# A change to a kernel

A Trainium2 kernel in raw Bass for eight cores. Each change is traced through the code before it is run; then its result is given, and at the end why.

## The inputs

From the reference program:

~~~python
D_MODEL = 1024
BATCH = 8
SEQ = 8192
DEPTH = 2
CHUNK = 128
GMLP_WIDTH = D_MODEL // 2
SGU_GROUPS = 4
SGU_GROUP_WIDTH = GMLP_WIDTH // SGU_GROUPS
DIFF_HEADS = 4
DIFF_HEAD_DIM = D_MODEL // 16
DIFF_QK_WIDTH = 2 * DIFF_HEADS * DIFF_HEAD_DIM
DIFF_V_WIDTH = DIFF_HEADS * 2 * DIFF_HEAD_DIM
ROPE_DIM = DIFF_HEAD_DIM // 4
ROPE_THETA = 500000.0
Q_BLOCK = 128
CONV_WIDTH = D_MODEL // 2
CONV_K = 3
N_BRANCHES = 3
BRANCH_WIDTH = 512
IN_WIDTH = 2 * GMLP_WIDTH + 2 * DIFF_QK_WIDTH + DIFF_V_WIDTH + 3 * CONV_WIDTH + N_BRANCHES * D_MODEL
D_FF = ((8 * D_MODEL // 3 + 255) // 256) * 256
ALPHA = (2 * DEPTH) ** 0.25
BETA = (8 * DEPTH) ** -0.25
EPS = 1e-5
MAX_POS_OFFSET = 4096
kernel_name = "hybrid_gmlp_diffattn_shortconv_deepnorm"
def setup_inputs(seed: int = 0) -> dict:
    key = jax.random.key(seed)
    ks = jax.random.split(key, 24)
    f32 = jnp.float32
    def nrm(k, shape, fan_in, scale=1.0):
        return jax.random.normal(k, shape, f32) * (scale * fan_in ** -0.5)
    def gain(k, shape):
        return 1.0 + 0.01 * jax.random.normal(k, shape, f32)
    def small(k, shape, s=0.01):
        return s * jax.random.normal(k, shape, f32)
    x = jax.random.normal(ks[0], (BATCH, SEQ, D_MODEL), f32)
    positions = (jax.random.randint(ks[1], (BATCH, 1), 0, MAX_POS_OFFSET, dtype=jnp.int32)
                 + jnp.arange(SEQ, dtype=jnp.int32)[None, :])
    return {
        "x": x,
        "positions": positions,
        "w_in": nrm(ks[2], (DEPTH, D_MODEL, IN_WIDTH), D_MODEL),
        "w_sgu": nrm(ks[3], (DEPTH, SGU_GROUPS, CHUNK, CHUNK), CHUNK),
        "b_sgu": gain(ks[4], (DEPTH, SGU_GROUPS, CHUNK)),
        "sgu_ln_g": gain(ks[5], (DEPTH, GMLP_WIDTH)),
        "sgu_ln_b": small(ks[6], (DEPTH, GMLP_WIDTH)),
        "lambda_q1": small(ks[7], (DEPTH, DIFF_HEAD_DIM), 0.1),
        "lambda_k1": small(ks[8], (DEPTH, DIFF_HEAD_DIM), 0.1),
        "lambda_q2": small(ks[9], (DEPTH, DIFF_HEAD_DIM), 0.1),
        "lambda_k2": small(ks[10], (DEPTH, DIFF_HEAD_DIM), 0.1),
        "subln_g": gain(ks[11], (DEPTH, 2 * DIFF_HEAD_DIM)),
        "conv_w": nrm(ks[12], (DEPTH, CONV_WIDTH, CONV_K), CONV_K),
        "w_branch": nrm(ks[13], (DEPTH, N_BRANCHES, BRANCH_WIDTH, D_MODEL), BRANCH_WIDTH),
        "w_o": nrm(ks[14], (DEPTH, D_MODEL, D_MODEL), D_MODEL, BETA),
        "ln1_g": gain(ks[15], (DEPTH, D_MODEL)),
        "ln1_b": small(ks[16], (DEPTH, D_MODEL)),
        "w_gate_up": nrm(ks[17], (DEPTH, D_MODEL, 2 * D_FF), D_MODEL),
        "w_down": nrm(ks[18], (DEPTH, D_FF, D_MODEL), D_FF, BETA),
        "ln2_g": gain(ks[19], (DEPTH, D_MODEL)),
        "ln2_b": small(ks[20], (DEPTH, D_MODEL)),
    }
~~~

## The kernel

This version passes the check below. Parts that the changes do not touch are left out, as marked.

~~~python
import contextlib
import math
import numpy as np
import concourse.bass as bass
import concourse.mybir as mybir
from concourse.bass_utils import run_bass_kernel_spmd
F32 = mybir.dt.float32
BF16 = mybir.dt.bfloat16
I32 = mybir.dt.int32
AF = mybir.ActivationFunctionType
ALU = mybir.AluOpType
AX = mybir.AxisListType
ENGS = ("pe", "act", "dve", "pool", "sp")
D = 1024
KC = 8
DEPTH = 2
TT = 512
DFF = 2816
NFF = 22
ALPHA = (2 * DEPTH) ** 0.25
EPS = 1e-5
ROPE_THETA = 500000.0
N_CORES = 8
BLK_LEN = [4096] * 8 + [4608] * 8 + [4096] * 2 + [4096] * 11 + [2816] * 8 + [2048]
NBLK = len(BLK_LEN)
BLK_OFF = [0]
for _x in BLK_LEN:
    BLK_OFF.append(BLK_OFF[-1] + _x)
WCOLS = BLK_OFF[-1]
SLOT = 4608
NSLOT = 3
NKV = 4
VW = 130
SM_L = 48
SM_LN1G, SM_LN1B, SM_LN2G, SM_LN2B, SM_SUBG, SM_CONV = 0, 8, 16, 24, 32, 33
SM_FS = 96
SM_TRI = 98
SM_ID = SM_TRI + 128
SM_WSG = SM_ID + 128
NSM = SM_WSG + DEPTH * 512
RW_L = 1920
RW_G, RW_B, RW_BS, RW_LAM, RW_SG = 0, 512, 1024, 1536, 1792
NRW = DEPTH * RW_L
MAGIC = 12582912.0
TWO_PI = 2.0 * math.pi
CW1 = 6.28125
CW2 = TWO_PI - CW1
PI_LO = 3.1415925
class Buf:
    __slots__ = ("name", "w", "r")
    def __init__(self, name=""):
        self.name = name
        self.w = {}
        self.r = {}
class Op:
    __slots__ = ("eng", "fn", "deps", "signals", "dma_key", "tok", "idx", "tag", "cost", "late", "table", "narrow")
class Prog:
    def __init__(self):
        self.ops = []
        self.dma_count = {}
        self.tag = ""
    def op(self, eng, fn, reads=(), writes=(), dma_key=None, cost=200, late=0, table="", narrow=False):
        o = Op()
        o.eng = eng
        o.fn = fn
        o.dma_key = dma_key
        o.signals = False
        o.tag = self.tag
        o.cost = cost
        o.late = late
        o.table = table
        o.narrow = narrow
        o.idx = len(self.ops)
        deps = set()
        for b in reads:
            deps.update(b.w.values())
        for b in writes:
            deps.update(b.w.values())
            deps.update(b.r.values())
        o.deps = deps
        key = ("dma", dma_key) if dma_key is not None else eng
        for b in reads:
            b.r[key] = o.idx
        for b in writes:
            b.w[key] = o.idx
        if dma_key is not None:
            n = self.dma_count.get(dma_key, 0) + 1
            self.dma_count[dma_key] = n
            o.tok = (("dma", dma_key), 16 * n)
        else:
            o.tok = None
        self.ops.append(o)
        if eng == "pe":
            self.last_pe = o.idx
        return o
    @staticmethod
    def _skip(p, o):
        return p.dma_key is None and o.dma_key is None and p.eng == "pe" and o.eng == "pe"
    def order(self):
        ops = self.ops
        n = len(ops)
        preds = [set(o.deps) for o in ops]
        last_pe = None
        last_key = {}
        runs = [[], []]
        kind = None
        for o in ops:
            if o.eng == "pe":
                if last_pe is not None:
                    preds[o.idx].add(last_pe)
                last_pe = o.idx
            if o.dma_key is not None:
                if o.dma_key in last_key:
                    preds[o.idx].add(last_key[o.dma_key])
                last_key[o.dma_key] = o.idx
            if o.table:
                k = o.table == "gelu"
                if k != kind:
                    runs = [runs[1], []]
                    kind = k
                preds[o.idx].update(runs[0])
                runs[1].append(o.idx)
        left = [len(p) for p in preds]
        succ = [[] for _ in ops]
        for i in range(n):
            for d in preds[i]:
                succ[d].append(i)
        ready = [0.0] * n
        free = {e: 0.0 for e in ENGS}
        soon = {e: [] for e in ENGS}
        later = {e: [] for e in ENGS}
        per = {e: [] for e in ENGS}
        table = ""
        wide = True
        wire = {e: 0.0 for e in ENGS}
        for o in ops:
            if left[o.idx] == 0:
                later[o.eng].append((0.0, o.idx))
        done = 0
        while done < n:
            best, be = None, None
            for e in ENGS:
                if soon[e]:
                    t = free[e]
                elif later[e]:
                    t = max(free[e], min(later[e])[0])
                else:
                    continue
                if best is None or t < best:
                    best, be = t, e
            keep = []
            for x in later[be]:
                if x[0] <= best:
                    soon[be].append(x[1])
                else:
                    keep.append(x)
            later[be] = keep
            i = min(soon[be])
            soon[be].remove(i)
            o = ops[i]
            per[be].append(o)
            c = o.cost
            if o.table and o.table != table:
                c += 1283
                table = o.table
            if be == "pe" and o.narrow == wide:
                c += 120
                wide = not o.narrow
            free[be] = best + c
            if o.dma_key is not None:
                wire[be] = max(wire[be], best + c) + o.late - 2000
                fin = wire[be] + 2000
            else:
                fin = best + c + o.late
            for j in succ[i]:
                p = ops[j]
                if i not in p.deps or (p.eng == be and o.dma_key is None):
                    r = best + c
                else:
                    r = fin + (150 if p.eng == "pe" else 95)
                if r > ready[j]:
                    ready[j] = r
                left[j] -= 1
                if left[j] == 0:
                    later[p.eng].append((ready[j], j))
            done += 1
        self.span = max(free.values())
        return per
    def resolve(self):
        ops = self.ops
        self.per = self.order()
        for o in ops:
            for d in o.deps:
                p = ops[d]
                if p.dma_key is None and not self._skip(p, o):
                    p.signals = True
        cnt = {e: 0 for e in ENGS}
        for e in ENGS:
            for o in self.per[e]:
                if o.dma_key is None and o.signals:
                    cnt[e] += 1
                    o.tok = (e, cnt[e])
        self.waits = [None] * len(ops)
        for e in ENGS:
            wd = {}
            for o in self.per[e]:
                need = {}
                for d in o.deps:
                    p = ops[d]
                    if self._skip(p, o) or p.tok is None:
                        continue
                    sk, v = p.tok
                    if v > need.get(sk, 0):
                        need[sk] = v
                ws = []
                for sk, v in need.items():
                    if v > wd.get(sk, 0):
                        wd[sk] = v
                        ws.append((sk, v))
                self.waits[o.idx] = ws
        return cnt
    def emit(self, nc, final_wait_tokens=()):
        self.resolve()
        sem_keys = list(ENGS) + [("dma", k) for k in self.dma_count]
        with contextlib.ExitStack() as st:
            sems = {}
            for k in sem_keys:
                nm = "s_" + (k if isinstance(k, str) else "d_" + str(k[1]))
                sems[k] = st.enter_context(nc.semaphore(nm))
            block = st.enter_context(nc.Block())
            per = self.per
            waits = self.waits
            def run(engine_name, eng):
                for o in per[engine_name]:
                    for s, v in waits[o.idx]:
                        eng.wait_ge(sems[s], v)
                    ins = o.fn(eng)
                    if o.dma_key is not None:
                        ins.then_inc(sems[("dma", o.dma_key)], 16)
                    elif o.signals:
                        ins.then_inc(sems[o.eng], 1)
                if engine_name == "sp":
                    for (s, v) in final_wait_tokens:
                        eng.wait_ge(sems[s], v)
            @block.tensor
            def _(e):
                run("pe", e)
            @block.scalar
            def _(e):
                run("act", e)
            @block.vector
            def _(e):
                run("dve", e)
            @block.gpsimd
            def _(e):
                run("pool", e)
            @block.sync
            def _(e):
                run("sp", e)
def build_program(S, lambda_inits):
    NT = S // TT
    NS = DEPTH * NT
    nc = bass.Bass("TRN2", target_bir_lowering=False)
    P = Prog()
    xT_d = nc.dram_tensor("xT", [D, S], F32, kind="ExternalInput").ap()
    pos_d = nc.dram_tensor("pos", [1, S], I32, kind="ExternalInput").ap()
    wst_d = nc.dram_tensor("wst", [DEPTH, 128, WCOLS], F32, kind="ExternalInput").ap()
    sm_d = nc.dram_tensor("sm", [128, NSM], F32, kind="ExternalInput").ap()
    rw_d = nc.dram_tensor("rw", [1, NRW], F32, kind="ExternalInput").ap()
    outT_d = nc.dram_tensor("outT", [D, S], F32, kind="ExternalOutput").ap()
    wbf_d = nc.dram_tensor("wbf", [DEPTH, 128, WCOLS], BF16, kind="Internal").ap()
    cs_d = nc.dram_tensor("cs", [128, 2, S], F32, kind="Internal").ap()
    kt_d = nc.dram_tensor("ktc", [DEPTH, 4, 128, S], BF16, kind="Internal").ap()
    qt_d = nc.dram_tensor("qtc", [2, 4, 128, TT], BF16, kind="Internal").ap()
    vv_d = nc.dram_tensor("vvc", [DEPTH, NT, 128, 4, 4 * VW], BF16, kind="Internal").ap()
    x1_d = nc.dram_tensor("x1f", [D, S], F32, kind="Internal").ap()
    x1b_d = nc.dram_tensor("x1b", [D, S], BF16, kind="Internal").ap()
# ... lines 278 to 282 left out
    with st:
        def sb(name, shape, dt):
            return st.enter_context(nc.sbuf_tensor(name, shape, dt))
        wring = sb("wring", [128, NSLOT, SLOT], BF16)
# ... lines 287 to 308 left out
        at = sb("at", [128, 2, 2, 128], F32)
# ... lines 310 to 313 left out
        NPG = 58
# ... lines 315 to 353 left out
        pp = [st.enter_context(nc.psum_tensor("pp%d" % i, [128, 1024], F32)) for i in range(4)]
# ... lines 355 to 364 left out
        pt_b = [Buf("pt%d" % i) for i in range(4)]
        at_b = [[Buf("at%d%d" % (i, k)) for k in range(2)] for i in range(2)]
        atq_b = [Buf("atq0"), Buf("atq1")]
        yn_b = [Buf("yn0"), Buf("yn1")]
# ... lines 369 to 385 left out
        def size(ap):
            k = 1
            for x in ap.shape[1:]:
                k *= x
            return k
        def whole(ap):
            k = 1
            for x in ap.shape:
                k *= x
            return k
        def dma(eng, out, in_, key, reads=(), writes=()):
            return P.op(eng, lambda e: e.dma_start(out=out, in_=in_), reads=reads, writes=writes, dma_key=key, cost=900 if eng == "pool" else 70, late=2000 + whole(out) * (4 if eng == "pool" and "w" in key else 2) // 330)
        def act(out, in_, func, reads, writes, scale=1.0, bias=None, accum=None):
            kw = {"scale": scale}
            if bias is not None:
                kw["bias"] = bias
            if accum is not None:
                kw["accum_out"] = accum
            tab = "gelu" if func == AF.Gelu else "ln" if func == AF.Ln else "exp" if func in (AF.Exp, AF.Tanh) else ""
            P.op("act", lambda e: e.activation(out=out, in_=in_, func=func, **kw), reads=reads, writes=writes,
                 cost=180 + 0.82 * size(out) + (190 if func == AF.Identity or accum is not None else 0), table=tab)
        def tt(eng, out, a, b, op, reads, writes):
            c = size(out)
            P.op(eng, lambda e: e.tensor_tensor(out=out, in0=a, in1=b, op=op), reads=reads, writes=writes,
                 cost=(600 if c < 8 else 100 + 2.3 * c) if eng == "pool" else 150 + 1.15 * c)
        def stt(out, a, scalar, b, op0, op1, reads, writes):
            P.op("dve", lambda e: e.scalar_tensor_tensor(out=out, in0=a, scalar=scalar, in1=b, op0=op0, op1=op1), reads=reads, writes=writes, cost=200 + size(out))
        def ts(out, a, s1, s2, op0, op1, reads, writes):
            c = 150 + 0.75 * size(out)
            if op1 is None:
                P.op("dve", lambda e: e.tensor_scalar(out=out, in0=a, scalar1=s1, scalar2=None, op0=op0), reads=reads, writes=writes, cost=c)
            else:
                P.op("dve", lambda e: e.tensor_scalar(out=out, in0=a, scalar1=s1, scalar2=s2, op0=op0, op1=op1), reads=reads, writes=writes, cost=c)
        def copy(eng, out, in_, reads, writes):
            P.op(eng, lambda e: e.tensor_copy(out=out, in_=in_), reads=reads, writes=writes, cost=150 + 0.6 * size(out))
        def recip(out, in_, reads, writes):
            P.op("dve", lambda e: e.reciprocal(out=out, in_=in_), reads=reads, writes=writes, cost=170)
        def fill(out, v, writes):
            P.op("dve", lambda e: e.memset(out, v), writes=writes, cost=200 + 0.5 * size(out))
        def mm(out, lhsT, rhs, start, stop, reads, bank, loose=False, narrow=False):
            c = (56 if narrow else 0.42 * size(out) + 2)
            if loose:
                P.op("pe", lambda e: e.matmul(out, lhsT=lhsT, rhs=rhs, start=start, stop=stop, skip_group_check=True), reads=reads, writes=[bank], cost=c, late=180)
            else:
                P.op("pe", lambda e: e.matmul(out, lhsT=lhsT, rhs=rhs, start=start, stop=stop), reads=reads, writes=[bank], cost=c, late=180, narrow=narrow)
        gp_state = {"i": 0}
        def gp_bank():
            i = gp_state["i"] % 2
            gp_state["i"] += 1
            return gb[i], gb_b[i]
        dma("sp", smt[:], sm_d[:, 0:SM_TRI], "c_sm", writes=[const_b])
        fill(cst[:], 0.0, [const_b])
        fill(cst[:, 0:1], 4.0 * EPS, [const_b])
        fill(cst[:, 8:10], -0.5, [const_b])
        fill(onesb[:], 1.0, [const_b])
        fill(carry[:], 0.0, [carry_b])
        fill(brow[:], 0.0, [const_b])
        fill(vst[:], 1.0, vst_b)
        RC = 1024
        tmpr = arena[:, 0:16, :].bitcast(F32).rearrange("p a c -> p (a c)")
        posi = arena[:, 16:20, :].bitcast(I32).rearrange("p a c -> p (a c)")
        rope_b = pg[0:20]
        def rope_chunk(r0):
            n = min(RC, S - r0)
            ang = tmpr[:, 0:n]
            kk = tmpr[:, RC:RC + n]
            yy = tmpr[:, 2 * RC:2 * RC + n]
            zz = tmpr[:, 3 * RC:3 * RC + n]
            tls = [csd_b[t] for t in range(r0 // TT, (r0 + n) // TT)]
            dma("sp", posi[:, 0:n], pos_d[:, r0:r0 + n].partition_broadcast(128), "c_p", writes=rope_b)
            copy("dve", ang, posi[:, 0:n], rope_b, rope_b)
            ts(ang, ang, smt[:, SM_FS:SM_FS + 1], None, ALU.mult, None, rope_b + [const_b], rope_b)
            ts(kk, ang, 1.0 / TWO_PI, MAGIC, ALU.mult, ALU.add, rope_b, rope_b)
            ts(kk, kk, -MAGIC, None, ALU.add, None, rope_b, rope_b)
            stt(yy, kk, -CW1, ang, ALU.mult, ALU.add, rope_b, rope_b)
            stt(yy, kk, -CW2, yy, ALU.mult, ALU.add, rope_b, rope_b)
            ts(zz, yy, PI_LO, -PI_LO, ALU.min, ALU.max, rope_b, rope_b)
            act(zz, zz, AF.Sin, rope_b, rope_b)
            dma("sp", cs_d[:, 1, r0:r0 + n], zz, "c_cs", reads=rope_b, writes=tls)
            ts(yy, yy, math.pi / 2, None, ALU.add, None, rope_b, rope_b)
            ts(kk, yy, math.pi, None, ALU.is_gt, None, rope_b, rope_b)
            stt(yy, kk, -TWO_PI, yy, ALU.mult, ALU.add, rope_b, rope_b)
            ts(ang, yy, PI_LO, -PI_LO, ALU.min, ALU.max, rope_b + tls, rope_b)
            act(ang, ang, AF.Sin, rope_b, rope_b)
            dma("sp", cs_d[:, 0, r0:r0 + n], ang, "c_cs", reads=rope_b, writes=tls)
        def setup():
# ... lines 472 to 483 left out
            for l in range(DEPTH):
# ... lines 485 to 505 left out
                act(lv[:, 386:388], lv[:, 384:386], AF.Exp, lb_, lb_)
                stt(cst[:, 1 + l:2 + l], lv[:, 387:388], -li, lv[:, 386:387], ALU.add, ALU.subtract, lb_, [const_b])
                ts(gsf[:, l, :], gsf[:, l, :], 1.0 - li, None, ALU.mult, None, [const_b], [const_b])
        def lt(s):
            return s // NT, s % NT
        def blocks_of(s):
            d = s - 1 if 0 <= s - 1 < NS else None
            i = s + 1 if 0 <= s + 1 < NS else None
            out = []
            if d is not None:
                out += [(lt(d)[0], b) for b in range(8, 18)]
            if i is not None:
                out += [(lt(i)[0], b) for b in (37, 2, 3, 0, 1, 4)]
            if d is not None:
                out += [(lt(d)[0], b) for b in range(18, 37)]
            if i is not None:
                out += [(lt(i)[0], b) for b in (5, 6, 7)]
            return out
# ... lines 524 to 528 left out
        for l_, b_ in wseq:
            if l_ == 0 and b_ not in cast_order:
                cast_order.append(b_)
        def cast_first(n):
            for b_ in cast_order[0:n]:
                src = slice(BLK_OFF[b_], BLK_OFF[b_ + 1])
                dma("pool", wbf_d[0, :, src], wst_d[0, :, src], "wc%d" % b_, writes=[wbf_b[0][b_]])
            del cast_order[0:n]
        def wblock(l, b):
            n = wst_["n"]
            wst_["n"] += 1
            assert wseq[n] == (l, b)
            while wst_["emitted"] <= min(n + NSLOT - 1, len(wseq) - 1):
                k = wst_["emitted"]
                l_, b_ = wseq[k]
                s_ = k % NSLOT
                src, slot = slice(BLK_OFF[b_], BLK_OFF[b_ + 1]), wring[:, s_, 0:BLK_LEN[b_]]
                dma("sp", slot, wbf_d[l_, :, src], "w%d" % s_, reads=[wbf_b[l_][b_]], writes=[wslot_b[s_]])
                wst_["emitted"] += 1
            return wring[:, n % NSLOT, :], wslot_b[n % NSLOT]
        def w8(l, b):
            wv, wb = wblock(l, b)
            return wv[:, 0:4096].rearrange("p (kc c) -> p kc c", kc=KC), wb
        bgq = []
        for l in range(1, DEPTH):
            for b in range(NBLK):
                for o0 in range(0, BLK_LEN[b], 1024):
                    bgq.append((l, b, BLK_OFF[b] + o0, min(1024, BLK_LEN[b] - o0)))
        bgn = {"i": 0}
        def background(upto):
            while bgn["i"] < min(upto, len(bgq)):
                l, b, c0, n = bgq[bgn["i"]]
                r = bgn["i"] % 4
                o = dma("pool", wbf_d[l, :, c0:c0 + n], wst_d[l, :, c0:c0 + n], "bg%d" % r, writes=[wbf_b[l][b], bgk_b[r]])
                o.deps.add(P.last_pe)
                bgn["i"] += 1
        bgk_b = [Buf("bgk%d" % i) for i in range(4)]
        steps = []
        for s in range(NS):
            l, t = lt(s)
            for c in range(4):
                for h in range(2):
                    for kb in range(t + 1):
                        diag = kb == t
                        steps.append((s, c, h, kb, 2 if diag and h == 0 else 4, kb == 0, diag))
        per_slot = [sum(1 for x in steps if x[0] == s) for s in range(NS)]
        qready = set()
        kvready = set()
        kvn = {"i": 0}
        tails = []
        def kvload(upto):
            while kvn["i"] <= min(upto, len(steps) - 1):
                i = kvn["i"]
                kvn["i"] += 1
                s, c, h, kb, nk, first, diag = steps[i]
                l = lt(s)[0]
                assert (l, kb) in kvready
                r = i % NKV
                dma("sp", kring[:, r, :], kt_d[l, c, :, kb * TT:(kb + 1) * TT], "kk%d" % r, reads=[ktd_b[l][kb]], writes=[kslot_b[r]])
                dma("sp", vring[:, r, :], vv_d[l, kb, :, c, :], "kv%d" % r, reads=[vvd_b[l][kb]], writes=[vslot_b[r]])
        def qk(i):
            s, c, h, kb, nk, first, diag = steps[i]
            assert s in qready
            r = i % NKV
            for half in range(nk // 2):
                for k2 in range(2):
                    kt = 2 * half + k2
                    for hh in range(2):
                        mm(pp[half][:, hh * 512 + k2 * 256:hh * 512 + k2 * 256 + 256],
                           kring[hh * 64:(hh + 1) * 64, r, kt * 128:(kt + 1) * 128],
                           q2[hh * 64:(hh + 1) * 64, s % 2, c, h * 256:(h + 1) * 256],
                           True, True, [kslot_b[r], q_b[s % 2]], sh_b[half], narrow=True)
            for half in range(nk // 2):
                p_ = (2 * i + half) % 4
                act(pt[:, p_, :], pp[half][:], AF.Exp, [sh_b[half]], [pt_b[p_]], scale=0.125)
                if diag and half == nk // 2 - 1:
                    v = pt[:, p_, :].rearrange("p (h a c) -> p h a c", h=2, a=4)[:, :, 0:4:3, :]
                    tt("dve", v, v, tri4[:], ALU.mult, [pt_b[p_], const_b], [pt_b[p_]])
        def pv(i):
            s, c, h, kb, nk, first, diag = steps[i]
            r = i % NKV
            todo = []
            for kt in range(nk):
                for hh in range(2):
                    for qs in range(2):
                        if diag and kt == nk - 1 and qs == 0:
                            continue
                        todo.append((kt, hh, qs))
            lastof = {}
            for k, (kt, hh, qs) in enumerate(todo):
                lastof[(hh, qs)] = k
            for k, (kt, hh, qs) in enumerate(todo):
                p_ = (2 * i + kt // 2) % 4
                o = hh * 512 + (kt % 2) * 256 + qs * 128
                mm(ob[qs][:, hh * 256:hh * 256 + 129], pt[:, p_, o:o + 128], vring[:, r, kt * VW:kt * VW + 129],
                   first and kt == 0 and hh == 0, diag and lastof[(hh, qs)] == k, [vslot_b[r], pt_b[p_]], ob_b[qs], loose=True)
        hd = {"n": 0}
        def post_head(i):
            s, c, h, kb, nk, first, diag = steps[i]
            l = lt(s)[0]
            n = hd["n"] % 2
            hd["n"] += 1
            tb = [tin_b[n]]
            for qs in range(2):
                rec = tin[:, n, 2 * qs:2 * qs + 2]
                recip(rec, ob[qs][:, 128:385:256], [ob_b[qs]], tb)
                ts(tin[:, n, 4 + qs:5 + qs], tin[:, n, 2 * qs + 1:2 * qs + 2], cst[:, 1 + l:2 + l], None, ALU.mult, None, tb + [const_b], tb)
                ts(at[:, n, qs, :], ob[qs][:, 0:128], tin[:, n, 2 * qs:2 * qs + 1], None, ALU.mult, None, tb + [ob_b[qs]], [at_b[n][qs]])
                stt(at[:, n, qs, :], ob[qs][:, 256:384], tin[:, n, 4 + qs:5 + qs], at[:, n, qs, :], ALU.mult, ALU.add, tb + [ob_b[qs], at_b[n][qs]], [at_b[n][qs]])
            for qs in range(2):
                act(atq[:, qs, :], at[:, n, qs, :], AF.Square, [at_b[n][qs]], [atq_b[qs], tin_b[n]], accum=tin[:, n, 6 + qs:7 + qs])
            ts(tin[:, n, 8:10], tin[:, n, 6:8], 1.0 / 128, EPS, ALU.mult, ALU.add, tb, tb)
            tt("pool", tin[:, n, 10:12], tin[:, n, 8:10], cst[:, 8:10], ALU.pow, tb + [const_b], tb)
            for qs in range(2):
                stt(yn[:, n, qs, :], at[:, n, qs, :], tin[:, n, 10 + qs:11 + qs], gsf[:, l, :], ALU.mult, ALU.mult, [at_b[n][qs], const_b] + tb, [yn_b[n]])
            tails.append([s, c, h, n, 0, 0.0])
        def tail(x):
            s, c, h, n = x[0:4]
            bk, bb = gp_bank()
            for qs in range(2):
                mm(bk[:, qs * 128:(qs + 1) * 128], yn[:, n, qs, :], idb[:], True, True, [yn_b[n], const_b], bb)
            act(yb_ap[s % 2][:, c, h * 256:(h + 1) * 256], bk[:, 0:256], AF.Copy, [bb], [yb_b[s % 2][c]])
        def age(steps_, mms):
            for x in tails:
                x[4] += steps_
                x[5] += mms
            while tails and (tails[0][4] >= 2 or tails[0][5] >= 32.0):
                tail(tails.pop(0))
        def flush_tails(s):
            while tails and tails[0][0] <= s:
                tail(tails.pop(0))
        def attn_step(i):
            s, c, h, kb, nk, first, diag = steps[i]
            if i == 0:
                kvload(2)
                qk(0)
            kvload(i + 3)
            if i + 1 < len(steps):
                qk(i + 1)
            age(1, 0.0)
            pv(i)
            if diag:
                post_head(i)
        def group(bk, bb, pairs, extra=()):
            n = len(pairs)
            for k, (lh, rh, rd) in enumerate(pairs):
                mm(bk, lh, rh, k == 0, k == n - 1, list(rd) + list(extra), bb)
        def xchunks(wv3, lo, xi, wb):
            return [(wv3[:, kc, lo:lo + 128], xb3[:, xi, kc, :], [xb_b[xi][kc], wb]) for kc in range(KC)]
        def ln_copies(oc, xi, sq_ap, sq_b):
            copy("dve", xb3[:, xi, oc, :], Bx[:, oc, :], [B_b[oc]], [xb_b[xi][oc]])
            act(sq_ap[:, oc, :], Bx[:, oc, :], AF.Square, [B_b[oc]], [sq_b[oc]])
        mean, rstd, msq = lnf_ap[:, 0, :], lnf_ap[:, 1, :], lnf_ap[:, 2, :]
        def ln_stats(xi, sq_ap, sq_b):
            bs, bsb = gp_bank()
            group(bs, bsb, [(onesb[:], xb3[:, xi, kc, :], [xb_b[xi][kc], const_b]) for kc in range(KC)])
            bq, bqb = gp_bank()
            group(bq, bqb, [(onesb[:], sq_ap[:, kc, :], [sq_b[kc], const_b]) for kc in range(KC)])
            ts(mean, bs, 1.0 / D, None, ALU.mult, None, [bsb], [lnf_b[0]])
            tt("dve", msq, mean, mean, ALU.mult, [lnf_b[0]], [lnf_b[2]])
            stt(msq, bq, 1.0 / D, msq, ALU.mult, ALU.subtract, [bqb, lnf_b[2]], [lnf_b[2]])
        def ln_rstd():
            act(rstd, msq, AF.Ln, [lnf_b[2], const_b], [lnf_b[1]], bias=cst[:, 0:1])
            act(rstd, rstd, AF.Exp, [lnf_b[1]], [lnf_b[1]], scale=-0.5)
        def ln_apply(kc, l, g_col, b_col, xi, dst):
# ... lines 694 to 702 left out
            else:
# ... lines 704 to 706 left out
                if l == DEPTH - 1:
                    out_toks.append(o.tok)
                else:
                    copy("dve", xb3[:, xi, kc, :], ostg_ap[:, r, :], [ostg_b[r]], [xb_b[xi][kc]])
        qt_v = qt_d.rearrange("a c (h g r) s -> a (c h) g r s", h=2, g=4)
        kt_v = kt_d.rearrange("l c (h g r) s -> l (c h) g r s", h=2, g=4)
        def plain_group(wv3, wb, g, xi, store):
            bk, bb = gp_bank()
            group(bk, bb, xchunks(wv3, g * 128, xi, wb))
            act(kst_ap[:, g, :], bk, AF.Copy, [bb], [kst_b[g]])
            store("act", g)
        def turn_group(wv3, wb, lo, xi, rt, rtb, ci):
            bk, bb = gp_bank()
            group(bk, bb, xchunks(wv3, lo, xi, wb))
            tt("dve", rt, bk, cst_t[:, ci, :], ALU.mult, [bb, cs_b], [rtb])
        def turn_add(r, store):
            tt("pool", kst_ap[:, 0, :], rt1_ap[:, r, :], rt2_ap[:, r, :], ALU.add, [rt1_b[r], rt2_b[r]], [kst_b[0]])
            store("sp", 0)
        def load_x(i):
            l, t = lt(i)
            xi = i % 3
            if l == 0:
                P.op("pool", lambda e: e.dma_start(out=xb3[:, xi, :, :], in_=xT_v[:, :, t * TT:(t + 1) * TT]), writes=xb_b[xi], dma_key="xb%d" % xi, cost=950, late=8000)
            else:
                dma("sp", xb3[:, xi, :, :], x1b_v[:, :, t * TT:(t + 1) * TT], "xl%d" % xi, reads=[x1bd_b[t]], writes=xb_b[xi])
            if t == 0:
                dma("sp", gbc[:], rw_d[:, l * RW_L:l * RW_L + 1024].rearrange("o (a c) -> o a c", a=2).partition_broadcast(128), "c_gb", writes=[gbc_b])
        def load_res(d, oc):
            l, t = lt(d)
            if l == 0:
                dma("sp", res[:, oc % 3, :], xT_v[:, oc, t * TT:(t + 1) * TT], "rs%d" % (oc % 3), writes=[res_b[oc % 3]])
            else:
                dma("sp", res[:, oc % 3, :], x1_v[:, oc, t * TT:(t + 1) * TT], "rs%d" % (oc % 3), reads=[x1d_b[t]], writes=[res_b[oc % 3]])
        def dense(s):
# ... lines 741 to 749 left out
            if d is not None:
# ... lines 751 to 757 left out
                for oc in range(8):
# ... lines 759 to 773 left out
                    tt("pool", mt_ap[:, 0, :], mt_ap[:, 0, :], mt_ap[:, 2, :], ALU.add, [mt_b[0], mt_b[2]], [mt_b[0]])
                    tt("pool", mg_ap[:, oc, :], mt_ap[:, 0, :], mt_ap[:, 1, :], ALU.add, [mt_b[0], mt_b[1]], [mg_b[oc]])
                P.tag = "w_o_ln1"
                for oc in range(8):
# ... lines 778 to 780 left out
                    group(bk, bb, [(wv3[:, kc, (oc % 4) * 128:(oc % 4 + 1) * 128], mg_ap[:, kc, :], [mg_b[kc], wb]) for kc in range(KC)])
                    stt(Bx[:, oc, :], res[:, oc % 3, :], 2.0 * ALPHA, bk, ALU.mult, ALU.add, [res_b[oc % 3], bb], [B_b[oc]])
                    if oc + 3 < 8:
                        load_res(d, oc + 3)
                    ln_copies(oc, xd, sq1_ap, sq1_b)
                    yield 8
            if i is not None:
                P.tag = "w_q"
                wv, wb = wblock(il, 37)
# ... lines 790 to 793 left out
                wv3, wb = w8(il, 2)
                def store_q(eng, g):
                    dma(eng, qt_v[ip, :, g], kst_ap[:, g, :], "qw%d" % g, reads=[kst_b[g]], writes=[qtd_b[ip]])
                def store_k(eng, g):
                    dma(eng, kt_v[il, :, g, :, it * TT:(it + 1) * TT], kst_ap[:, g, :], "kw%d" % g, reads=[kst_b[g]], writes=[ktd_b[il][it]])
                turn_group(wv3, wb, 0, xi, rt1_ap[:, 0, :], rt1_b[0], 0)
                turn_add(0, store_q)
# ... lines 801 to 804 left out
                dma("sp", q2[:, ip, :, :], qt_d[ip].rearrange("c p s -> p c s"), "ql%d" % ip, reads=[qtd_b[ip]], writes=[q_b[ip]])
                qready.add(i)
            if d is not None:
                P.tag = "ln1"
                ln_stats(xd, sq1_ap, sq1_b)
                yield 16
            todo1 = [lambda: ln_rstd()] + [(lambda kc: lambda: ln_apply(kc, dl, SM_LN1G, SM_LN1B, xd, None))(kc) for kc in range(8)] if d is not None else []
            if i is not None:
                P.tag = "w_k"
                wv3, wb = w8(il, 3)
# ... lines 815 to 821 left out
                todo1 = todo1[5:]
            if i is not None:
                P.tag = "cluster"
                wv3, wb = w8(il, 0)
                for sub in range(4):
# ... lines 827 to 830 left out
                    act(vtr, bk, AF.Gelu, [bb], vtb)
                    P.op("dve", (lambda r, vtr: lambda e: e.bn_stats(out=vtin[:, r, 0:6], in_=vtr))(r, vtr), reads=vtb, writes=vsb, cost=690)
                    P.op("dve", (lambda r: lambda e: e.bn_aggr(out=vtin[:, r, 6:8], in_=vtin[:, r, 0:6]))(r), reads=vsb, writes=vsb)
                    ts(vtin[:, r, 8:9], vtin[:, r, 7:8], EPS, None, ALU.add, None, vsb, vsb)
                    tt("pool", vtin[:, r, 9:10], vtin[:, r, 8:9], cst[:, 8:9], ALU.pow, vsb + [const_b], vsb)
                    stt(vtr, vtr, vtin[:, r, 6:7], gbc[:, 0, :], ALU.subtract, ALU.mult, vtb + vsb + [gbc_b], vtb)
                    stt(vb_ap[:, sub, :], vtr, vtin[:, r, 9:10], gbc[:, 1, :], ALU.mult, ALU.add, vtb + vsb + [gbc_b], [vb_b[sub]])
                wv3, wb = w8(il, 1)
                for j in range(4):
# ... lines 840 to 851 left out
                dma("sp", vv_d[il, it], vst[:].rearrange("p c a e -> p c (a e)"), "vw", reads=vst_b, writes=[vvd_b[il][it]])
                kvready.add((il, it))
                for g in range(4):
                    bk, bb = gp_bank()
# ... lines 856 to 863 left out
            if d is not None:
                P.tag = "ffn_gu"
                for jb in range(11):
                    wv3, wb = w8(dl, 18 + jb)
                    for jj in range(2):
                        j = 2 * jb + jj
                        r = j % 2
                        bk, bb = gp_bank()
                        group(bk, bb, xchunks(wv3, 2 * jj * 128, xd, wb))
                        act(th_ap[:, r, :], bk, AF.Tanh, [bb], [th_b[r]], scale=0.5)
                        stt(tg_ap[:, r, :], th_ap[:, r, :], 1.0, bk, ALU.add, ALU.mult, [th_b[r], bb], [tg_b[r], bb])
                        yield 8
                        bk, bb = gp_bank()
                        group(bk, bb, xchunks(wv3, (2 * jj + 1) * 128, xd, wb))
                        tt("dve", hm_ap[:, j, :], tg_ap[:, r, :], bk, ALU.mult, [tg_b[r], bb], [hm_b[j]])
                        yield 8
                P.tag = "down_ln2"
                for oc in range(8):
                    wv, wb = wblock(dl, 29 + oc)
                    wv3 = wv[:, 0:2816].rearrange("p (kc c) -> p kc c", kc=NFF)
                    bk, bb = gp_bank()
                    for kc in range(NFF):
                        mm(bk, wv3[:, kc, :], hm_ap[:, kc, :], kc == 0, kc == NFF - 1, [hm_b[kc], wb], bb)
                        if kc in (6, 14):
                            yield 8
                    stt(Bx[:, oc, :], Bx[:, oc, :], 2.0 * ALPHA, bk, ALU.mult, ALU.add, [B_b[oc], bb], [B_b[oc]])
                    ln_copies(oc, xd, sq2_ap, sq2_b)
                    yield 6
                if dl == DEPTH - 1:
                    dst = (outT_v, dt_, [])
                else:
                    dst = (x1_v, dt_, [x1d_b[dt_]])
                todo2 = [lambda: ln_stats(xd, sq2_ap, sq2_b), lambda: None, lambda: ln_rstd()]
                todo2 += [(lambda kc: lambda: ln_apply(kc, dl, SM_LN2G, SM_LN2B, xd, dst))(kc) for kc in range(8)]
                cost2 = [16] + [0] * 10
            else:
                todo2, cost2 = [], []
            if i is not None:
                P.tag = "w_conv"
                sml = il * SM_L
                for ci in range(12):
                    j, kind = ci // 3, ci % 3
                    if ci % 4 == 0:
                        wv3, wb = w8(il, 5 + ci // 4)
                    bk, bb = gp_bank()
                    group(bk, bb, xchunks(wv3, (ci % 4) * 128, xi, wb))
                    if kind == 0:
                        act(cgc_ap, bk, AF.Copy, [bb], [cgc_b])
                    elif kind == 1:
                        copy("pool", hcv[:, 0:2], carry[:, il, j, :], [carry_b], raw_b)
                        tt("dve", hcv[:, 2:514], cgc_ap, bk, ALU.mult, [cgc_b, bb], raw_b)
                        copy("pool", carry[:, il, j, :], hcv[:, 512:514], raw_b, [carry_b])
                        w0, w1, w2 = (smt[:, sml + SM_CONV + j * 3 + k:sml + SM_CONV + j * 3 + k + 1] for k in range(3))
                        ts(cacc_ap, hcv[:, 0:512], w0, None, ALU.mult, None, raw_b + [const_b], [cacc_b])
                        stt(cacc_ap, hcv[:, 1:513], w1, cacc_ap, ALU.mult, ALU.add, raw_b + [const_b, cacc_b], [cacc_b])
                        stt(cacc_ap, hcv[:, 2:514], w2, cacc_ap, ALU.mult, ALU.add, raw_b + [const_b, cacc_b], [cacc_b])
                    else:
                        tt("dve", yc_ap[ip][:, j, :], cacc_ap, bk, ALU.mult, [cacc_b, bb], [yc_b[ip][j]])
                    extra = 0
                    if todo2 and ci >= 1:
                        todo2.pop(0)()
                        extra = cost2.pop(0)
                    yield 8 + extra
            for f in todo2:
                f()
            if d is not None and dl < DEPTH - 1:
                dma("act", x1b_v[:, :, dt_ * TT:(dt_ + 1) * TT], xb3[:, xd, :, :], "x1b%d" % xd, reads=xb_b[xd], writes=[x1bd_b[dt_]])
            if not (i is not None):
                yield 16
        nstep = 0
        bg_lo = min(2, NT - 3)
        bg_steps = sum(per_slot[bg_lo:NT - 2])
        bg_lo_step = sum(per_slot[0:bg_lo])
# ... lines 937 to 944 left out
        for s in range(-1, NS + 1):
# ... lines 946 to 951 left out
            k = 0
            while live or rem_s:
                if rem_s and (not live or acc >= rem_d / rem_s):
                    rem_d -= acc
                    acc = 0.0
# ... lines 957 to 959 left out
                    if bg_lo <= s < NT - 2:
                        background(math.ceil(len(bgq) * (nstep - bg_lo_step) / bg_steps))
                    continue
                c = next(gen, None)
# ... lines 964 to 969 left out
                if s < 1:
                    cast_first(2)
                if early and s < 1 and k % 4 == 0:
                    early.pop(0)()
            while early and (s == 0 or len(early) > (S // RC) // 2):
                early.pop(0)()
        fin = {}
        for s_, v_ in out_toks:
            fin[s_] = max(fin.get(s_, 0), v_)
        P.emit(nc, final_wait_tokens=list(fin.items()))
    build_program.last_prog = P
    return nc, len(P.ops)
def _wstream(w_in, w_branch, w_o, w_gate_up, w_down):
    def fm(cols):
        K = cols.shape[0]
        return cols.reshape(K // 128, 128, cols.shape[1]).transpose(1, 0, 2).reshape(128, -1)
# ... lines 986 to 996 left out
    for j in range(4):
        for src in (cg, xc, bg):
            conv_cols.append(src[:, j * 128:(j + 1) * 128])
    conv = np.concatenate(conv_cols, axis=1)
    turned = [c * 128 + h * 64 + 16 * g + r for g in range(4) for c in range(4) for h in range(2) for r in range(16)]
# ... lines 1002 to 1017 left out
        parts.append(fm(np.concatenate(cols, axis=1)))
# ... lines 1019 to 1024 left out
def _const_tables():
    tri = (np.arange(128)[:, None] <= np.arange(128)[None, :]).astype(np.float32)
    fs = np.zeros((128,), np.float32)
    inv_freq = (np.float32(ROPE_THETA) ** (-np.arange(0, 16, 2, dtype=np.float32) / np.float32(16))).astype(np.float32)
    for p in range(128):
        r = p % 16
        fs[p] = -inv_freq[r] if r < 8 else inv_freq[r - 8]
    return tri, fs
# ... lines 1033 to 1059 left out
_CACHE = {}
# ... lines 1061 to 1064 left out
    key = S
    if key not in _CACHE:
# ... lines 1067 to 1078 left out
def kernel(**inputs):
    x = np.asarray(inputs["x"])
    B, S, _ = x.shape
    assert B == N_CORES
    return run_cores(inputs, N_CORES, S)
~~~

## The check

Each version is built for the chip and then run in the instruction-level simulator with its race detector on. The run must end, and the outputs must be finite and agree with the reference within bounds. A version can fail by a data race, a semaphore race, a deadlock, NaN or inf, wrong values, a read of memory that it has not written, or a refusal by the build. The simulator fills memory that was never written with NaN and refuses most reads of bytes that still belong to an earlier tile.

## Change 1, to the kernel above

~~~diff
--- before.py
+++ after.py
@@ -51,14 +51,15 @@
     def __init__(self, name=""):
         self.name = name
         self.w = {}
-        self.r = {}
+        self.r = []
 class Op:
-    __slots__ = ("eng", "fn", "deps", "signals", "dma_key", "tok", "idx", "tag", "cost", "late", "table", "narrow")
+    __slots__ = ("eng", "fn", "deps", "signals", "dma_key", "tok", "idx", "tag", "cost", "late", "table", "narrow", "unit")
 class Prog:
     def __init__(self):
         self.ops = []
         self.dma_count = {}
         self.tag = ""
+        self.unit = 0
     def op(self, eng, fn, reads=(), writes=(), dma_key=None, cost=200, late=0, table="", narrow=False):
         o = Op()
         o.eng = eng
@@ -70,17 +71,20 @@
         o.late = late
         o.table = table
         o.narrow = narrow
+        o.unit = self.unit if eng == "pe" else None
         o.idx = len(self.ops)
         deps = set()
         for b in reads:
             deps.update(b.w.values())
         for b in writes:
             deps.update(b.w.values())
-            deps.update(b.r.values())
+            deps.update(b.r)
+            b.r = []
         o.deps = deps
+        deps.discard(o.idx)
         key = ("dma", dma_key) if dma_key is not None else eng
         for b in reads:
-            b.r[key] = o.idx
+            b.r.append(o.idx)
         for b in writes:
             b.w[key] = o.idx
         if dma_key is not None:
@@ -100,15 +104,13 @@
         ops = self.ops
         n = len(ops)
         preds = [set(o.deps) for o in ops]
-        last_pe = None
         last_key = {}
         runs = [[], []]
         kind = None
+        units = {}
         for o in ops:
             if o.eng == "pe":
-                if last_pe is not None:
-                    preds[o.idx].add(last_pe)
-                last_pe = o.idx
+                units.setdefault(o.unit, []).append(o.idx)
             if o.dma_key is not None:
                 if o.dma_key in last_key:
                     preds[o.idx].add(last_key[o.dma_key])
@@ -120,11 +122,23 @@
                     kind = k
                 preds[o.idx].update(runs[0])
                 runs[1].append(o.idx)
-        left = [len(p) for p in preds]
+        jobs = []
+        job_of = [None] * n
+        for o in ops:
+            if o.eng != "pe":
+                job_of[o.idx] = len(jobs)
+                jobs.append([o.idx])
+            elif units[o.unit][0] == o.idx:
+                for i in units[o.unit]:
+                    job_of[i] = len(jobs)
+                jobs.append(units[o.unit])
+        left = [0] * len(jobs)
         succ = [[] for _ in ops]
         for i in range(n):
             for d in preds[i]:
-                succ[d].append(i)
+                if job_of[d] != job_of[i]:
+                    succ[d].append(i)
+                    left[job_of[i]] += 1
         ready = [0.0] * n
         free = {e: 0.0 for e in ENGS}
         soon = {e: [] for e in ENGS}
@@ -133,11 +147,11 @@
         table = ""
         wide = True
         wire = {e: 0.0 for e in ENGS}
-        for o in ops:
-            if left[o.idx] == 0:
-                later[o.eng].append((0.0, o.idx))
+        for j, job in enumerate(jobs):
+            if left[j] == 0:
+                later[ops[job[0]].eng].append((0.0, j))
         done = 0
-        while done < n:
+        while done < len(jobs):
             best, be = None, None
             for e in ENGS:
                 if soon[e]:
@@ -155,35 +169,44 @@
                 else:
                     keep.append(x)
             later[be] = keep
-            i = min(soon[be])
-            soon[be].remove(i)
-            o = ops[i]
-            per[be].append(o)
-            c = o.cost
-            if o.table and o.table != table:
-                c += 1283
-                table = o.table
-            if be == "pe" and o.narrow == wide:
-                c += 120
-                wide = not o.narrow
-            free[be] = best + c
-            if o.dma_key is not None:
-                wire[be] = max(wire[be], best + c) + o.late - 2000
-                fin = wire[be] + 2000
-            else:
-                fin = best + c + o.late
-            for j in succ[i]:
-                p = ops[j]
-                if i not in p.deps or (p.eng == be and o.dma_key is None):
-                    r = best + c
+            j = min(soon[be])
+            soon[be].remove(j)
+            done += 1
+            for i in jobs[j]:
+                o = ops[i]
+                per[be].append(o)
+                c = o.cost
+                if o.table and o.table != table:
+                    c += 1283
+                    table = o.table
+                if be == "pe":
+                    best = max(best, ready[i])
+                    if o.narrow == wide:
+                        c += 120
+                        wide = not o.narrow
+                free[be] = best + c
+                if o.dma_key is not None:
+                    wire[be] = max(wire[be], best + c) + o.late - 2000
+                    fin = wire[be] + 2000
                 else:
-                    r = fin + (150 if p.eng == "pe" else 95)
-                if r > ready[j]:
-                    ready[j] = r
-                left[j] -= 1
-                if left[j] == 0:
-                    later[p.eng].append((ready[j], j))
-            done += 1
+                    fin = best + c + o.late
+                for k in succ[i]:
+                    p = ops[k]
+                    if i not in p.deps or (p.eng == be and o.dma_key is None):
+                        r = best + c
+                    else:
+                        r = fin + (150 if p.eng == "pe" else 95)
+                    if r > ready[k]:
+                        ready[k] = r
+                    q = job_of[k]
+                    left[q] -= 1
+                    if left[q] == 0:
+                        at, off = 0.0, 0.0
+                        for m in jobs[q]:
+                            at = max(at, ready[m] - off)
+                            off += ops[m].cost
+                        later[p.eng].append((at, q))
+                best += c
         self.span = max(free.values())
         return per
     def resolve(self):
@@ -429,7 +452,10 @@
             else:
                 P.op("pe", lambda e: e.matmul(out, lhsT=lhsT, rhs=rhs, start=start, stop=stop), reads=reads, writes=[bank], cost=c, late=180, narrow=narrow)
         gp_state = {"i": 0}
+        def new_unit():
+            P.unit += 1
         def gp_bank():
+            new_unit()
             i = gp_state["i"] % 2
             gp_state["i"] += 1
             return gb[i], gb_b[i]
@@ -590,6 +616,7 @@
             s, c, h, kb, nk, first, diag = steps[i]
             assert s in qready
             r = i % NKV
+            new_unit()
             for half in range(nk // 2):
                 for k2 in range(2):
                     kt = 2 * half + k2
@@ -614,6 +641,7 @@
                         if diag and kt == nk - 1 and qs == 0:
                             continue
                         todo.append((kt, hh, qs))
+            new_unit()
             lastof = {}
             for k, (kt, hh, qs) in enumerate(todo):
                 lastof[(hh, qs)] = k
@@ -886,6 +914,7 @@
                         mm(bk, wv3[:, kc, :], hm_ap[:, kc, :], kc == 0, kc == NFF - 1, [hm_b[kc], wb], bb)
                         if kc in (6, 14):
                             yield 8
+                            new_unit()
                     stt(Bx[:, oc, :], Bx[:, oc, :], 2.0 * ALPHA, bk, ALU.mult, ALU.add, [B_b[oc], bb], [B_b[oc]])
                     ln_copies(oc, xd, sq2_ap, sq2_b)
                     yield 6
~~~

### Trace

1. The diff in order.
 - `Buf.r` becomes a list; `Op` gains `unit`; `Prog.unit` starts at 0.
 - `op`: a write takes all of `b.r` as deps and empties it; a read appends.
 - `order`: the `last_pe` chain goes. PE ops of one unit form one job, every other op is its own job, and `left` counts edges per job.
 - The scheduling loop places whole jobs and tracks `ready`, `free` and `wire` inside them.
 - `new_unit()` is called in `gp_bank`, `qk`, `pv`, and after the two inner yields of the `down_ln2` group.
 - No tile, bank, shape, index or DMA changes. The PE issue order does.

2. Buffer hazards. Do reads before the last one stay protected now that PE units can change places? Take `wslot_b[0]`: a `w0` DMA writes it and 8 matmuls of each of several groups read it. The old dict kept only `r["pe"]`, the last reader, which sufficed under the PE chain. Now `b.r.append(o.idx)` keeps all of them, and the next `w0` DMA runs `deps.update(b.r)`. Units reading the slot may swap, yet the DMA waits for the largest PE token among them. The same holds for `q_b`, `kslot_b`, `vslot_b`, `pt_b`, `yb_b` and `hm_b`. Closed by the list.

3. Emptying the list: is a reader lost when `b.r = []` runs? Writer W1 holds deps on every reader so far. The next writer W2 takes `b.w.values()`, which includes W1, so W2 follows W1, which followed the readers. Later readers also depend on W1. An op that both reads and writes (`rope_b`) empties the list first and then appends itself; the following op takes it from there. `kst_b[0]` trip: pool add, `qw0` read, second pool add (deps `qw0`), `kw0` read, third pool add (deps `kw0` and the second add). Nothing is dropped.

4. `b.w` still keeps one index per key. Can an earlier PE write be missed? Every writer depends on all current entries, so writers of one buffer form a chain. With `gb` bank 0: group A kc 0..7, ACT read, group B kc 0 depends on A kc 7 and on the read. B's unit cannot be placed before A's. The `stt` that writes `[tg_b[r], bb]` puts a `dve` entry in, and the next matmul on that bank takes it too. Stale entries add only redundant edges.

5. PE to PE edges have no wait (`_skip`). Does the stream respect them? Across jobs, `left` holds the later unit back; inside a job, `units[o.unit]` is in program order. The Trainium skill's TensorE page states that matmuls start and complete in program order, and only LDWEIGHTS is pulled ahead. Weight reads from SBUF are guarded by the semaphore waits preceding their matmul in the stream, as before. A reader elsewhere that waits on a later PE token therefore has the earlier ones as well.

6. Accumulation in `ob`. `pv(i)` has `start` only for `first and kt == 0 and hh == 0`; a swapped step would clear bits wrongly. All its matmuls write `ob_b[qs]`. For a head with kb = 0, 1, 2: `pv` of kb=1 depends on `pv` of kb=0 through `w["pe"]`; the next head's `pv` depends on post_head's `recip`, `ts` and `stt` reads. Within a unit hh=0 precedes hh=1 at kt=0. Order is fixed, so the zero-region clear happens before the second half's data.

7. The split `down_ln2` group: kc 0..6, yield, `new_unit()`, kc 7..14, yield, `new_unit()`, kc 15..21. During a yield an attention step may raise `P.unit` for `qk`, `pv` or a tail. The call placed after the yield gives a fresh number, so kc 7 does not join the `pv` unit. All three parts write the same `bb`, so they chain. A tail between them takes the other bank. Two tails in one group would return to the down bank, but generation order does not read the schedule, so bank assignment and write sequence per bank are unchanged.

8. Does merging matmuls into a job make a cycle, leaving `be` as None? Every edge runs forward in index and units are contiguous stretches of the PE sequence. A cycle therefore needs a non-PE op lying between the first and last matmul of one unit, fed by an early matmul and feeding a later one.
 - `group`: only its `mm` calls, with nothing between.
 - `tail`: 2 `mm`, then the copy.
 - `qk`: both halves' matmuls, 4 or 8, then the exps.
 - `pv`: only `mm`; `post_head` follows, and the next printed matmul starts a new unit.
 - Down parts: 7, 8 and 7 matmuls.
 `wblock` is called before `gp_bank` in printed code. Some matmul bodies (within the cluster and branch parts) are left out and are not guessed at.

9. Job accounting. `preds` are sets; each cross-job edge adds one to `left[job_of[i]]` and one entry in `succ[d]`, and each entry is taken off once when `d` is placed. Edges within a job are in neither. The first trip seeds jobs with `left[j] == 0`; a job with three external edges reaches zero at the third decrement and enters `later` once. The last trip ends at `done == len(jobs)`, with all members appended to `per`. Local names `j`, `k`, `q`, `at` do not overwrite live state.

10. Deadlock at run time? The global placement order is topological at job level and in order within jobs. Each engine list is a projection of it, and every wait names a token placed earlier. No circular wait can form. The `background` dep on `P.last_pe` is a backward index, covered too.

11. Semaphores. PE tokens are numbered after the order is final, in `self.per["pe"]`, and only PE increments that semaphore. DMA tokens are given in program order and `last_key` still keeps each key's issue order. Are two of one key in flight with an ambiguous wait? `kk0` at steps 0 and 4: the second writes `kslot_b[0]`, so it depends on the first DMA and on the `qk(0)` reads. `kw1` is separated by the ACT write to `kst_b[1]`, which waits for the earlier read. `w0` follows the previous `w0`. These close.

12. More PE ops now signal, since every PE reader becomes a dep. Totals rise to tens of thousands at S=8192. No printed line shows a maximum semaphore value, so this stays a residual risk.

13. PSUM rules. Row tiles in `qk` (`hh` 0 and 1) write columns 0..511 and 512..1023 of `pp[half]`, which are different banks, and no other printed unit writes those. Engine collisions are excluded by the bank buffers. Moving a unit of the other `gb` bank between parts of a down group touches another bank, hence another zero region.

14. Weighing: no printed line breaks. The riskiest new freedom is PE units passing each other while slots are reloaded and `ob` accumulates; `b.r.append(o.idx)` with `deps.update(b.r)` closes the first and the `ob_b` writer chain closes the second. Remaining doubt lies in left-out matmul bodies that might put a non-PE op inside one unit, and in the larger semaphore counts. The forecast is a pass.

Verdict before the run: it passes the check (chance of passing: 88 in 100).

### Result

The version passed the check. It also gave the right result on a Trainium2 chip.

## Why change 1 passed

A near version failed with a data race:

~~~text
RaceCondition: Single-core race (core 0)
READ(wring) without proper synchronization with prior op WRITE(wring) that updates s_d_w2 to 64, but this READ only waited on s_d_w2 >= 48. The prior op is SDMA packets on HWDGE queue of SP (qSPDynamicHW) engines 0,1,2,3,4,5,6,7,8,9,10,11,12,13,14,15 (#59 on engine 0).
Prior Instruction I-154957 :  SP DMACopy out=[dt.bfloat16@wring_set+9216:[[13824, 128], [1, 4096]]] in=[dt.bfloat16@wbf_set+12288:[[147456, 128], [1, 4096]]] queue=qSPDynamicHW mode=Copy oob_is_err=True cce_op=AluOpType.bypass single_packet=False ant_dge_precooked=True  update:S[s_d_w2]+=16
[cut]
~~~

From that version to this one:

~~~diff
--- before.py
+++ after.py
@@ -52,5 +52,5 @@
         self.name = name
         self.w = {}
-        self.r = {}
+        self.r = []
 class Op:
     __slots__ = ("eng", "fn", "deps", "signals", "dma_key", "tok", "idx", "tag", "cost", "late", "table", "narrow", "unit")
@@ -79,9 +79,11 @@
         for b in writes:
             deps.update(b.w.values())
-            deps.update(b.r.values())
+            deps.update(b.r)
+            b.r = []
         o.deps = deps
+        deps.discard(o.idx)
         key = ("dma", dma_key) if dma_key is not None else eng
         for b in reads:
-            b.r[key] = o.idx
+            b.r.append(o.idx)
         for b in writes:
             b.w[key] = o.idx
~~~

The change lets PE units pass one another, so the last reader in program order need not be the last to run. The easiest thing to break is the reload of a `wring` slot. `b.r.append(o.idx)` records every matmul that reads the slot, and `deps.update(b.r)` makes the next DMA depend on all of them. `b.r = []` loses nothing, because the writer that empties the list already depends on those readers and later writers depend on that writer.

The near version kept `b.r[key] = o.idx`, one PE reader per buffer. Its message shows a read that waited for `s_d_w2 >= 48`, the third load of slot 2, while the load that raises it to 64 was not ordered with that read. The write starts at 9216 = 2 * 4608, so it is slot 2, and takes `wbf` from 12288, which is block 3. Likely the unordered read belongs to an earlier group of the preceding block in that slot, placed after the group whose index the dict kept; the message does not name it.

In the original kernel the `last_pe` chain protected the same dict: the last PE reader in program order also came last in the stream. The deciding rule, that every reader must be kept once readers can be reordered, comes from the code; the message fits it, and the version that differs from the near one only in these lines passed.

The trace in hindsight. The forecast was right. Step 2 decided it: the dict "sufficed under the PE chain", and the list replaces it once units may swap. Step 3 rightly closed the emptying of the list, and steps 4 and 6 the order of writers per bank. Step 8 left the omitted matmul bodies open and step 12 the larger semaphore counts; the simulator pass and the right result on the chip settle both for the configuration that was run. No run of another configuration is shown.

To carry over. When a scheduler may reorder an engine's operations that used to stay in program order, check each dependency record that keeps only one index per engine: a writer must depend on every reader since the last write, not on the last one in program order.
